# A change to a kernel

A Trainium2 kernel in Tile for eight cores. Each change is traced through the code before it is run; then its result is given, and at the end why.

## The inputs

From the reference program:

~~~python
D_MODEL = 1024
BATCH = 1
SEQ = 1024
DEPTH = 1
CTX_LEN = 256
GRID_W = 64
HEAD_DIM = 64
GQA_HEADS = 8
GQA_KV_HEADS = 2
GQA_GROUP = GQA_HEADS // GQA_KV_HEADS
DIFF_HEADS = 4
DIFF_V_DIM = 2 * HEAD_DIM
MIX_WIDTH = GQA_HEADS * HEAD_DIM + DIFF_HEADS * DIFF_V_DIM
A_Q_COLS = GQA_HEADS * HEAD_DIM
A_KV_COLS = GQA_KV_HEADS * HEAD_DIM
B_QK_COLS = DIFF_HEADS * 2 * HEAD_DIM
B_V_COLS = DIFF_HEADS * DIFF_V_DIM
QKV_COLS = A_Q_COLS + 2 * A_KV_COLS + 2 * B_QK_COLS + B_V_COLS
Q_BLOCK = 128
ROPE_THETA = 10000.0
N_EXPERTS = 32
TOP_K = 4
D_FF = D_MODEL
SWIGLU_ALPHA = 1.702
SWIGLU_LIMIT = 7.0
EXPERT_BLOCK = 128
N_MOD = 6
EPS = 1e-6
kernel_name = 'hybrid_gqa_diffattn_moe_dit_layer'
_drawn_inputs = setup_float32
def setup_float32(seed: int = 0) -> dict:
    key = jax.random.key(0)
    ks = jax.random.split(key, 21)
    f32 = jnp.float32
    nrm = lambda k, shape, s: jax.random.normal(k, shape, f32) * s
    return {
        'x': nrm(ks[0], (BATCH, SEQ, D_MODEL), 1.0),
        'c': nrm(ks[1], (BATCH, D_MODEL), 1.0),
        'ctx': nrm(ks[2], (BATCH, CTX_LEN, D_MODEL), 1.0),
        'c_ctx': nrm(ks[3], (D_MODEL,), 1.0),
        'w_ada': nrm(ks[4], (DEPTH, D_MODEL, N_MOD * D_MODEL), 0.5 * D_MODEL ** -0.5),
        'b_ada': nrm(ks[5], (DEPTH, N_MOD * D_MODEL), 0.02),
        'g_attn': 1.0 + nrm(ks[6], (DEPTH, D_MODEL), 0.05),
        'w_qkv': nrm(ks[7], (DEPTH, D_MODEL, QKV_COLS), D_MODEL ** -0.5),
        'gqa_q_norm': 1.0 + nrm(ks[8], (DEPTH, HEAD_DIM), 0.05),
        'gqa_k_norm': 1.0 + nrm(ks[9], (DEPTH, HEAD_DIM), 0.05),
        'diff_lambda': nrm(ks[10], (DEPTH, 4, HEAD_DIM), 0.1),
        'diff_subln': 1.0 + nrm(ks[11], (DEPTH, DIFF_V_DIM), 0.05),
        'w_o': nrm(ks[12], (DEPTH, MIX_WIDTH, D_MODEL), MIX_WIDTH ** -0.5),
        'g_ffn': 1.0 + nrm(ks[13], (DEPTH, D_MODEL), 0.05),
        'w_router': nrm(ks[14], (DEPTH, D_MODEL, N_EXPERTS), D_MODEL ** -0.5),
        'b_router': nrm(ks[15], (DEPTH, N_EXPERTS), 0.01),
        'w_in': nrm(ks[16], (DEPTH, N_EXPERTS, D_MODEL, 2 * D_FF), D_MODEL ** -0.5),
        'b_in': nrm(ks[17], (DEPTH, N_EXPERTS, 2 * D_FF), 0.02),
        'w_out': nrm(ks[18], (DEPTH, N_EXPERTS, D_FF, D_MODEL), D_FF ** -0.5),
        'b_out': nrm(ks[19], (DEPTH, N_EXPERTS, D_MODEL), 0.02),
        'g_final': 1.0 + nrm(ks[20], (D_MODEL,), 0.05),
    }
def setup_float32(seed=0):
    import zlib
    import numpy as np
    out = dict(_drawn_inputs(seed))
    spreads = {}
    factors = {'g_attn': 5.981,
     'gqa_q_norm': 8.0,
     'gqa_k_norm': 8.0,
     'diff_lambda': 3.655,
     'diff_subln': 3.831,
     'b_router': 21.079,
     'b_in': 23.407,
     'b_out': 29.661,
     'g_ffn': 3.292}
    for name, (base, spread) in spreads.items():
        noise = np.random.default_rng([zlib.crc32(name.encode()), seed]).standard_normal(out[name].shape)
        drawn = base * np.exp(spread * noise) if base else spread * noise
        out[name] = __import__('jax').numpy.asarray(drawn.astype(out[name].dtype))
    for name, factor in factors.items():
        out[name] = (out[name] * factor).astype(out[name].dtype)
    return out
def setup_inputs():
    return {k: jnp.asarray(v).astype(jnp.bfloat16) for k, v in setup_float32(0).items()}
~~~

## The kernel

This version passes the check below. Parts that the changes do not touch are left out, as marked.

~~~python
import math
import numpy as np
import concourse.bass as bass
from concourse import mybir
from concourse.engine_type import EngineType
F32 = mybir.dt.float32
BF = mybir.dt.bfloat16
# ... lines 8 to 20 stand in the diff
        "w_in": (None, ex, None, None),
        "b_in": (None, ex, None),
        "w_out": (None, ex, None, None),
        "b_out": (None, ex, None),
    }
def _tables():
    rows = 1024 // 64
    row = np.repeat(np.arange(rows, dtype=np.float32), 64)
    col = np.tile(np.arange(64, dtype=np.float32), rows)
    inv = 10000.0 ** (-np.arange(16, dtype=np.float32) / 16)
    ang = np.stack([row[:, None] * inv, col[:, None] * inv], axis=1).astype(np.float32)
    cos, sin = np.cos(ang), np.sin(ang)
    c = np.stack([cos, cos], axis=2).reshape(1024, 64)
    s = np.stack([-sin, sin], axis=2).reshape(1024, 64)
    f = lambda a: a.reshape(8, 128, 64).transpose(1, 0, 2).reshape(128, 512)
# ... lines 36 to 50 stand in the diff
def kernel(tc, ins, outs):
    nc = tc.nc
    V, A, P, T, S = nc.vector, nc.scalar, nc.gpsimd, nc.tensor, nc.sync
    out = outs[0]
    x_in, ctx_in = ins["x"][0], ins["ctx"][0]
    w_ada, b_ada, w_qkv = ins["w_ada"][0], ins["b_ada"][0], ins["w_qkv"][0]
    w_in, w_out = ins["w_in"][0], ins["w_out"][0]
# ... lines 58 to 64 stand in the diff
    with tc.sbuf_pool(name="arena", bufs=1) as ar, tc.sbuf_pool(name="sm", bufs=1) as sm, tc.sbuf_pool(
        name="wk", bufs=2
    ) as wk:
        def at(name, shape, dt, off):
            return ar.tile(shape, dt, name=name, tag=name, offset=off)
        x_sb = at("x_sb", [128, 10, 1024], BF, 0)
        xT = at("xT", [128, 8, 1280], FR, 20480)
        wx = at("wx", [128, 8, 448], FR, 61440)
        wcx = at("wcx", [128, 8, 384], FR, 75776)
        wq = at("wq", [128, 8, 448], BF, 88064)
# ... lines 75 to 77 left out
        wa1 = at("wa1", [128, 8, 256], BF, 127488)
        wa2 = at("wa2", [128, 8, 512], BF, 131584)
# ... lines 80 to 82 left out
        vec = sm.tile([18, 128], BF, name="vec")
        vec2 = sm.tile([76, 128], BF, name="vec2")
        gq = sm.tile([128, 2, 64], BF, name="gq")
        idf = sm.tile([128, 128], F32, name="idf")
        xo = sm.tile([128, 1024], BF, name="xo")
        tabs = at("tabs", [128, 2, 8, 64], F32, 139776)
        cst = sm.tile([128, NCST - 128], F32, name="cst")
        dl = sm.tile([128, 4, 64], BF, name="dl")
        subg = sm.tile([128, 128], BF, name="subg")
        brt = sm.tile([128, 32], BF, name="brt")
        wrt = sm.tile([128, 8, 32], BF, name="wrt")
        idb = sm.tile([128, 128], BF, name="idb")
        idr = sm.tile([128, 128], FR, name="idr")
        idh = sm.tile([128, 128], F16, name="idh")
# ... lines 97 to 108 stand in the diff
        vb = sm.tile([128, 10, 129], F16, name="vb")
        lam = sm.tile([128, 1], F32, name="lam")
        ss = sm.tile([128, 10], F32, name="ss")
        rs = sm.tile([128, 10], F32, name="rs")
        mods = sm.tile([128, 8, 5], F32, name="mods")
# ... lines 114 to 121 stand in the diff
        mxb = sm.tile([128, 16 + 128], BF, name="mxb")
        m1x = sm.tile([128, 5], F32, name="m1x")
        def rsqrt(dst, src, n, scale):
            tmp = wk.tile([128, n], F32, name="rsq", tag=f"rsq{n}")
            V.tensor_scalar(tmp[:], src, scale, EPS, op0=ALU.mult, op1=ALU.add)
            P.tensor_tensor(dst, tmp[:], half[:, 0:n], ALU.pow)
        pid = S.partition_id()
        kv = pid // 4
        dh = pid // 2
        wo = at("wo", [128, 8, 1024], BF, 20480)
        rowb = at("rowb", [128, 4, 1024], F32, 36864)
        boutb = at("boutb", [128, 4, 1024], BF, 53248)
# ... lines 134 to 158 stand in the diff
            A.dma_start(out=vec[8:16, :], in_=ins["c_ctx"][:].rearrange("(a b) -> a b", b=128))
            A.dma_start(out=idf[:], in_=cst_d[:, 0:128])
            wa1v = w_ada[:, bass.ds(pid * 256, 256)].rearrange("(k p) c -> p k c", p=128)
            S.dma_start(out=wa1[:, 0:4], in_=wa1v[:, 0:4])
            S.dma_start(out=vec[16:18, :], in_=b_ada[bass.ds(pid * 256, 256)].rearrange("(a b) -> a b", b=128))
            S.dma_start(out=wa1[:, 4:8], in_=wa1v[:, 4:8])
            S.dma_start(out=xo[:], in_=x_in[bass.ds(pid * 128, 128), :])
            A.dma_start(out=x_sb[:, 0:2, :], in_=ctx_in.rearrange("(t p) d -> p t d", p=128))
            wqv = w_qkv.rearrange("(k p) c -> p k c", p=128)
            def wq_load(lo, w, src):
                return S.dma_start(out=wq[:, :, lo : lo + w], in_=wqv[:, :, bass.ds(src, w)])
            wq_load(64, 64, kv * 64 + 512)
            wq_load(192, 64, pid * 64 + 1280)
            S.dma_start(out=vec2[0:8, :], in_=ins["g_attn"][0].rearrange("(a b) -> a b", b=128))
# ... lines 173 to 176 left out
            A.activation(warm[:], warm[:], AF.Exp)
            P.memset(half[:], -0.5)
            P.memset(onesh[:], 1.0)
            P.memset(zt[:], 0.0)
            for c in range(2):
                V.memset(qT[c][64:128, :].bitcast(F32), 0.0)
                P.memset(kT[c][64:128, :].bitcast(F32), 1.0)
            V.tensor_copy(idb[:], idf[:])
            V.tensor_copy(idr[:], idf[:])
            psa = tc.psum_pool(name="psa", bufs=1, reuse_waits="tile")
            pp = psa.__enter__()
            banks = dict(tp=(0, 1), mm=(2, 7), qkv=(3, 4), tq=(5, 6), sp=(0, 2), st=(4, 5), po=(6, 7), pe=(0, 1, 2, 3), a=(7,), b=(0, 1), h=(2, 3), c=(4,))
            turn = {}
            def pt_(name, shape, dt, tag):
                k = turn[tag] = turn.get(tag, -1) + 1
                bk = banks[tag]
                return pp.tile(shape, dt, name=f"{name}_{tag}{k}", tag=f"{name}_{tag}{k}", offset=2048 * bk[k % len(bk)])
            vps = pt_("vps", [128, 18], BF, "tp")
            T.transpose(vps[:], vec[:], idb[0:18, 0:18])
            V.tensor_copy(vc[:], vps[:])
            e1 = sm.tile([128, 16], F32, name="e1")
            A.activation(e1[:], vc[:, 0:16], AF.Exp, scale=-1.0)
            V.tensor_scalar(e1[:], e1[:], 1.0, None, op0=ALU.add)
            V.reciprocal(e1[:], e1[:])
            sf = sm.tile([128, 2, 8], F32, name="sf")
            V.tensor_tensor(sf[:].rearrange("p v k -> p (v k)"), vc[:, 0:16], e1[:], ALU.mult)
            sc4 = sm.tile([128, 8, 4], BF, name="sc4")
# ... lines 204 to 207 left out
            mp = pt_("mp", [128, 2, 4], F32, "mm")
            for i in range(2):
                for k in range(8):
                    T.matmul(mp[:, i, :], wa1[:, k, i * 128 : i * 128 + 128], sc4[:, k, :], start=k == 0, stop=k == 7)
            m1s = sm.tile([128, 2, 4], F32, name="m1s")
            V.tensor_copy(m1s[:], mp[:])
            m1 = m1x[:, 0:4].rearrange("p (a b) -> p a b", a=2)
            V.tensor_tensor(m1, m1s[:, :, 0:2], m1s[:, :, 2:4], ALU.add)
            m1i = V.tensor_tensor(m1, m1, vc[:, 16:18].unsqueeze(2).to_broadcast([128, 2, 2]), ALU.add)
            scr = at("scr", [128, 1024], BF, 95232)
            A.activation(scr[:], xo[:], AF.Square, accum_out=m1x[:, 4:5])
            with tc.collective(replica_groups=GROUPS, shared_outs=[mods[:]], sems=1) as cc:
                inc = cc.remote_dma_broadcast_einops(mods[:], m1x[:], remote_sem=cc.sems[0], repeat="R p i -> S p R i")
                cc.wait_inc(cc.sems[0], inc, acquire=[mods[:]])
# ... lines 222 to 311 left out
            def heads_t(t0, t1, chs):
                n = t1 - t0
                for ch in chs:
# ... lines 315 to 317 left out
                    off = (t0 if ch % 2 else t0 - 2) * 128
# ... lines 319 to 423 left out
            with tc.collective(replica_groups=GROUPS, shared_outs=[modrow_d[:, :]], sems=1) as cc:
                inc = cc.remote_dma_broadcast_einops(
                    modrow_d[:, :], m2r[:], remote_sem=cc.sems[0], repeat="R i p -> S (R i) p"
                )
                cc.wait_inc(cc.sems[0], inc, acquire=[modrow_d[:, :]])
# ... lines 429 to 441 left out
            def row_max(s, j):
                c, h = order[s]
                i = 4 * h + 2 * (j // 3)
                sp = pt_("sp", [128, 1024], F32, "sp")
# ... lines 446 to 456 left out
                else:
# ... lines 458 to 465 left out
                    V.tensor_reduce(
                        mxp[:, c, i : i + 2, 1],
                        sp[:, 0:512].rearrange("p (n f) -> p n f", n=2),
                        axis=AX.X,
# ... lines 470 to 490 left out
            def mix_v(s, i):
# ... lines 492 to 498 left out
                rec = wk.tile([128, 1], F32, name="rec", tag="rec")
                V.reciprocal(rec[:], po[:, dv : dv + 1])
                if s >= 2:
                    V.tensor_scalar(send[c][:, 4 * h + i, :], po[:, 0:dv], rec[:], None, op0=ALU.mult)
                else:
                    late.append((send[c][:, 4 * h + i, :], po[:, 0:dv], rec[:]))
            def scale_out():
                while late:
                    A.mul(*late.pop(0))
            def exchange(c):
                with tc.collective(replica_groups=GROUPS, shared_outs=[recv[c][:]], sems=1) as cc:
                    inc = cc.remote_dma_broadcast_einops(
                        recv[c][:], send[c][:], remote_sem=cc.sems[0], rearrange="R p S f -> S p R f"
                    )
                    cc.wait_inc(cc.sems[0], inc, acquire=[recv[c][:]])
            mix = at("mix", [128, 1024], F16, 167584)
            mixT = at("mixT", [128, 8, 128], F16, 169632)
# ... lines 516 to 519 left out
            A2 = rowb[:, 2, :]
            wrf = sm.tile([128, 8, 32], FR, name="wrf")
            def diff_stats():
                V.scalar_tensor_tensor(dd[:], recv[1][:, 1:8:2, :], lam[:], recv[1][:, 0:8:2, :], op0=ALU.mult, op1=ALU.add)
                V.tensor_tensor(sqd[:], dd[:], dd[:], ALU.mult)
                V.tensor_reduce(s4[:], sqd[:], axis=AX.X, op=ALU.add)
                rsqrt(r4[:], s4[:], 4, 1.0 / 128)
            def diff_mix():
                V.tensor_scalar(r4[:], r4[:], 1.0 - lam_init, None, op0=ALU.mult)
                for hh in range(4):
                    V.scalar_tensor_tensor(
# ... lines 531 to 534 left out
                        op0=ALU.mult,
                        op1=ALU.mult,
                    )
            pieces = [(s, j) for s in range(4) for j in range(6)]
            def more_max(n):
                for _ in range(n):
# ... lines 541 to 547 left out
            rope_a(6)
            more_max(2)
            heads_t(6, 10, (1, 0))
            S.dma_start(out=wo[:], in_=ins["w_o"][0].rearrange("(k p) c -> p k c", p=128))
            S.dma_start(
                out=rowb[:].rearrange("p a b -> p (a b)"),
                in_=modrow_d[:, :].flatten().partition_broadcast(128),
            )
# ... lines 556 to 562 stand in the diff
            set_max(0)
            lam_init = 0.8 - 0.6 * math.exp(0.0)
            for s in range(4):
                for kt in range(10):
                    weigh(s, kt)
                    if s == 0 or kt in (0, 2, 3, 5, 7, 8):
                        more_max(1)
                    if (s, kt) in ((0, 8), (1, 5), (2, 5)):
# ... lines 571 to 575 left out
                    if s == 1 and kt == 8:
                        V.tensor_tensor(lp[:], dl[:, 0:4:2, :], dl[:, 1:4:2, :], ALU.mult)
                        V.tensor_reduce(ls[:], lp[:], axis=AX.X, op=ALU.add)
                        A.activation(ls[:], ls[:], AF.Exp)
                        V.tensor_tensor(lam[:], ls[:, 1:2], ls[:, 0:1], ALU.subtract)
                        V.tensor_scalar(lam[:], lam[:], -lam_init, None, op0=ALU.add)
                    if (s, kt) == (3, 9):
                        diff_stats()
                if s == 2:
                    exchange(1)
                    V.scalar_tensor_tensor(A2, A2, 1.0, gff[:], op0=ALU.add, op1=ALU.mult)
                    P.tensor_copy(wrf[:], wrt[:])
# ... lines 588 to 591 left out
            gtok = sm.tile([128, 8, 4], F32, name="gtok")
            h2 = at("h2", [128, 1024], FR, 154272)
            h2b = [at(f"h2b{n}", [128, 512], BF, 162464 + 1024 * n) for n in range(2)]
            h2T = at("h2T", [128, 8, 128], FR, 158368)
            pws = [pt_(f"pw{n}", [128, 512], F32, "b") for n in range(2)]
            def project_out(kk):
                mt = pt_("mt", [128, 4, 128], F16, "a")
                for k in range(4):
                    kx = 4 * kk + k
                    T.transpose(mt[:, k, :], mix[:, kx * 128 : kx * 128 + 128], idh[:])
                V.tensor_copy(mixT[:, 4 * kk : 4 * kk + 4], mt[:])
                for n in range(2):
                    for k in range(4 * kk, 4 * kk + 4):
                        T.matmul(
# ... lines 606 to 608 left out
            A.copy(mix[:, 0:512].rearrange("p (r f) -> p r f", r=8), recv[0][:])
# ... lines 610 to 614 left out
            for n in range(2):
                sl = slice(n * 512, n * 512 + 512)
                V.tensor_tensor(x1[:, sl], pws[n][:], rowb[:, 0, sl], ALU.mult)
                V.tensor_tensor(x1[:, sl], x1[:, sl], xo[:, sl], ALU.add)
                A.activation(sqx[:, sl], x1[:, sl], AF.Square, accum_out=s1[:, n : n + 1])
            V.tensor_tensor(xa[:, 0:512], x1[:, 0:512], A2[:, 0:512], ALU.mult)
            V.tensor_tensor(s1[:, 0:1], s1[:, 0:1], s1[:, 1:2], ALU.add)
            rsqrt(r1[:], s1[:, 0:1], 1, 1.0 / 1024)
            V.tensor_tensor(xa[:, 512:1024], x1[:, 512:1024], A2[:, 512:1024], ALU.mult)
            lg = pt_("lg", [128, 32], F32, "c")
            for n in range(2):
                sl = slice(n * 512, n * 512 + 512)
                V.scalar_tensor_tensor(h2[:, sl], xa[:, sl], r1[:], rowb[:, 1, sl], op0=ALU.mult, op1=ALU.add)
                A.copy(h2b[n][:], h2[:, sl].bitcast(F32))
            for n in range(2):
                ht = pt_("ht", [128, 4, 128], F32, "h")
                for k in range(4):
                    kx = 4 * n + k
                    T.matmul(ht[:, k, :], h2[:, kx * 128 : kx * 128 + 128], idr[:], start=True, stop=True)
                V.tensor_copy(h2T[:, 4 * n : 4 * n + 4], ht[:])
            for k in range(8):
                T.matmul(lg[:], h2T[:, k, :], wrf[:, k, :], start=k == 0, stop=k == 7)
            def gather_h(n):
                sl = slice(n * 512, n * 512 + 512)
                with tc.collective(replica_groups=GROUPS, shared_outs=[h2_d[:, sl]], sems=1) as cc:
                    inc = cc.remote_dma_broadcast_einops(
                        h2_d[:, sl], h2b[n][:], remote_sem=cc.sems[0], repeat="R p f -> S (R p) f"
                    )
                    cc.wait_inc(cc.sems[0], inc, acquire=[h2_d[:, sl]])
            gather_h(0)
            lgs = sm.tile([128, 32], F32, name="lgs")
            V.tensor_tensor(lgs[:], lg[:], brt[:], ALU.add)
# ... lines 647 to 649 left out
            V.tensor_scalar(ngm[:], m8[:, 0:1], -1.0, None, op0=ALU.mult)
            ex = sm.tile([128, 32], F32, name="ex")
            A.activation(ex[:], lgs[:], AF.Exp, bias=ngm[:])
            gsum = sm.tile([128, 1], F32, name="gsum")
            V.scalar_tensor_tensor(ex[:], lgs[:], m8[:, 3:4], ex[:], op0=ALU.is_ge, op1=ALU.mult, accum_out=gsum[:])
            V.reciprocal(gsum[:], gsum[:])
            V.tensor_scalar(ex[:], ex[:], gsum[:], None, op0=ALU.mult)
            with tc.collective(replica_groups=GROUPS, shared_outs=[gtok[:]], sems=1) as cc:
                inc = cc.remote_dma_broadcast_einops(
                    gtok[:], ex[:], remote_sem=cc.sems[0], rearrange="R p (S e) -> S p R e", sizes=dict(e=4)
                )
# ... lines 661 to 783 stand in the diff
                vcol[:, 12:76].rearrange("p (e g f) -> p e g f", e=4, g=2)[:, :, 1, :],
                1.0,
# ... lines 786 to 837 stand in the diff
~~~

## The check

Each version is built for the chip and then run in the instruction-level simulator with its race detector on. The run must end, and the outputs must be finite and agree with the reference within bounds. A version can fail by a data race, a semaphore race, a deadlock, NaN or inf, wrong values, a read of memory that it has not written, or a refusal by the build. The simulator fills memory that was never written with NaN and refuses most reads of bytes that still belong to an earlier tile. Tile gives a tile its slot at its first write; tiles of one tag take their slots in the order in which the code first writes them, while other ready work may be reordered; a deadlock over slots is found when the kernel is built.

## Change 1, to the kernel above

~~~diff
--- before.py
+++ after.py
@@ -8,13 +8,14 @@
 FR = mybir.dt.float32r
 F16 = mybir.dt.float16
 U32 = mybir.dt.uint32
+I32 = mybir.dt.int32
 ALU = mybir.AluOpType
 AF = mybir.ActivationFunctionType
 AX = mybir.AxisListType
 GROUPS = [list(range(8))]
 EPS = 1e-6
-CAP = 192
-BLKS = [(0, 128), (128, 64)]
+TL = 64
+CAP = 128 + TL
 def input_shard_spec():
     ex = ("core_a", "core_b", "hbm")
     return {
@@ -36,15 +37,24 @@
     return np.concatenate([f(c), f(s)], axis=1).astype(np.float32)
 def _consts():
     p = np.arange(128, dtype=np.float32)[:, None]
+    j = np.tile(np.arange(8, dtype=np.float32)[None, :], (128, 1))
+    one = np.ones_like(p)
+    h, t = p // 64, p % 64
     return np.concatenate(
         [
             np.eye(128, dtype=np.float32),
             np.tile(np.arange(1, CAP + 1, dtype=np.float32)[None, :], (128, 1)),
+            np.triu(np.ones((128, 128), dtype=np.float32)),
             p + 1,
-            1025 + p,
-            1025 + 128 + p,
-            np.tile(np.arange(8, dtype=np.float32)[None, :], (128, 1)),
-            np.triu(np.ones((128, 128), dtype=np.float32)),
+            128 * j,
+            512 * h + t + 64 * j,
+            1024 + p,
+            2 * (1152 + p % TL),
+            one,
+            2 * one,
+            0 * one,
+            (p >= TL) * 1.0,
+            CAP * (j[:, 0:6]),
         ],
         axis=1,
     ).astype(np.float32)
@@ -58,7 +68,7 @@
     b_in, b_out = ins["b_in"][0], ins["b_out"][0]
     tab = nc.inline_tensor(_tables(), name="rope_tab")
     cst_d = nc.inline_tensor(_consts(), name="const_tab")
-    NCST = 128 + CAP + 3 + 8 + 128
+    NCST = 128 + CAP + 128 + 17 + 6 + 6
     modrow_d = nc.dram_tensor("modrow", [32, 128], F32)
     h2_d = nc.dram_tensor("h2all", [1024, 1024], BF)
     y_d = nc.dram_tensor("ypart", [1280, 1024], BF)
@@ -97,12 +107,13 @@
         trih = sm.tile([128, 128], F16, name="trih")
         onesh = sm.tile([128, 128], F16, name="onesh")
         half = sm.tile([128, 32], F32, name="half")
-        zt = sm.tile([128, 1024], BF, name="zt")
+        zt = at("zt", [128, 1024], BF, 121344)
         warm = sm.tile([128, 1], F32, name="warm")
         iota1 = cst[:, 0:CAP]
-        pcol = cst[:, CAP : 1 + CAP]
-        trash = [cst[:, 1 + CAP : 2 + CAP], cst[:, 2 + CAP : 3 + CAP]]
-        jrow = cst[:, 3 + CAP : 11 + CAP]
+        C0 = CAP + 128
+        pcol, jcol, rcol = cst[:, C0 : C0 + 1], cst[:, C0 + 1 : C0 + 9], cst[:, C0 + 9 : C0 + 17]
+        spare, mulc, hadd = cst[:, C0 + 17 : C0 + 19], cst[:, C0 + 19 : C0 + 21], cst[:, C0 + 21 : C0 + 23]
+        capr = cst[:, C0 + 23 : C0 + 29]
         vcol = sm.tile([128, 76], F32, name="vcol")
         vc = sm.tile([128, 18], F32, name="vc")
         va = sm.tile([128, 10, 65], F16, name="va")
@@ -114,8 +125,8 @@
         m2r = sm.tile([4, 128], F32, name="m2r")
         av = sm.tile([128, 2, 8], F32, name="av")
         shh = sm.tile([128, 2, 8], F16, name="shh")
-        bx = sm.tile([128, 448], F32, name="bx")
-        bc = sm.tile([128, 384], F32, name="bc")
+        bx = at("bx", [128, 448], F32, 123392)
+        bc = at("bc", [128, 384], F32, 125184)
         s2 = sm.tile([128, 10, 2], F32, name="s2")
         r2 = sm.tile([128, 10, 2], F32, name="r2")
         mxp = sm.tile([128, 2, 8, 2], F32, name="mxp")
@@ -134,25 +145,19 @@
         x1 = at("x1", [128, 1024], F32, 61440)
         gff = at("gff", [128, 1024], BF, 65536)
         gfi = at("gfi", [128, 1024], BF, 67584)
-        chunks = []
-        def wchunk(e, kind, h):
-            i = len(chunks)
-            ct = at(f"wc{i}", [128, 8, 512] if kind < 2 else [128, 4, 1024], BF, 69632 + 8192 * (i % 10))
+        chunks = {}
+        def wsrc(e, kind, h):
             if kind < 2:
-                src = w_in[e, :, kind * 1024 + h * 512 : kind * 1024 + h * 512 + 512].rearrange("(k p) c -> p k c", p=128)
-            else:
-                src = w_out[e, h * 512 : h * 512 + 512, :].rearrange("(k p) c -> p k c", p=128)
-            S.dma_start(out=ct[:], in_=src)
-            chunks.append(ct)
-            return ct
-        def load_expert(e):
-            d = {}
-            for h in range(2):
-                d[0, h] = wchunk(e, 0, h)
-                d[1, h] = wchunk(e, 1, h)
-            d[2, 0] = wchunk(e, 2, 0)
-            d[2, 1] = wchunk(e, 2, 1)
-            return d
+                return w_in[e, :, kind * 1024 + h * 512 : kind * 1024 + h * 512 + 512].rearrange("(k p) c -> p k c", p=128)
+            return w_out[e, h * 512 : h * 512 + 512, :].rearrange("(k p) c -> p k c", p=128)
+        def wshape(kind):
+            return [128, 8, 512] if kind < 2 else [128, 4, 1024]
+        wlist = [(e, kind, h) for e in range(4) for kind, h in ((0, 0), (1, 0), (0, 1), (1, 1), (2, 0), (2, 1))]
+        def load_weights(i0, i1):
+            for i in range(i0, i1):
+                e, kind, h = wlist[i]
+                chunks[wlist[i]] = at(f"wc{i}", wshape(kind), BF, 69632 + 8192 * (i % 10))
+                S.dma_start(out=chunks[wlist[i]][:], in_=wsrc(e, kind, h))
         ORDER = {EngineType.PE, EngineType.Activation, EngineType.DVE, EngineType.SP}
         with tc.manual_schedule(engines=ORDER):
             S.dma_start(out=vec[0:8, :], in_=ins["c"][0].rearrange("(a b) -> a b", b=128))
@@ -556,7 +561,7 @@
             S.dma_start(out=gff[:], in_=ins["g_ffn"][0].partition_broadcast(128))
             S.dma_start(out=gfi[:], in_=ins["g_final"][:].partition_broadcast(128))
             S.dma_start(out=boutb[:], in_=b_out.partition_broadcast(128))
-            wts = [load_expert(0)]
+            load_weights(0, 10)
             more_max(2)
             lp = sm.tile([128, 2, 64], F32, name="lp")
             ls = sm.tile([128, 2], F32, name="ls")
@@ -661,123 +666,6 @@
                 cc.wait_inc(cc.sems[0], inc, acquire=[gtok[:]])
             gather_h(1)
             psa.__exit__(None, None, None)
-            ptok = sm.tile([128, 8, 4], F32, name="ptok")
-            iota_h = sm.tile([128, CAP], F16, name="iota_h")
-            P.tensor_copy(iota_h[:], iota1)
-            mskh = sm.tile([128, 8, 4], F16, name="mskh")
-            meta = sm.tile([128, 8, 4, 3], F16, name="meta")
-            P.tensor_copy(trih[:], cst[:, 11 + CAP : 139 + CAP])
-            P.tensor_copy(meta[:, :, :, 0], pcol.unsqueeze(2).to_broadcast([128, 8, 4]))
-            P.tensor_copy(meta[:, :, :, 1], jrow.unsqueeze(2).to_broadcast([128, 8, 4]))
-            with tc.psum_pool(name="ps4", bufs=1, reuse_waits="tile") as pp:
-                V.tensor_scalar(mskh[:], gtok[:], 0.0, None, op0=ALU.is_gt)
-                V.tensor_copy(meta[:, :, :, 2], gtok[:])
-                cp = pp.tile([128, 8, 4], F32, name="cp")
-                T.matmul(cp[:], trih[:], mskh[:], start=True, stop=False)
-                for j in range(7):
-                    T.matmul(
-                        cp[:, j + 1 : 8, :],
-                        onesh[:],
-                        mskh[:, j : j + 1, :].to_broadcast([128, 7 - j, 4]),
-                        start=False,
-                        stop=j == 6,
-                    )
-                V.tensor_tensor(ptok[:], cp[:], mskh[:], ALU.mult)
-        wts += [load_expert(e) for e in range(1, 4)]
-        with tc.psum_pool(name="ps5", bufs=2, reuse_waits="tile") as pp, tc.psum_pool(
-            name="ps5b", bufs=3, reuse_waits="tile"
-        ) as pf:
-            nslot = [0]
-            def ew(name, shape, dt, off):
-                nslot[0] += 1
-                return at(f"{name}_{nslot[0]}", shape, dt, off)
-            def dispatch(e):
-                b = e % 2
-                base = 154272 if b else 0
-                sh = ew("S", [128, 8, CAP], F16, base)
-                for j in range(8):
-                    V.tensor_scalar(sh[:, j, :], iota_h[:], ptok[:, j, e : e + 1], None, op0=ALU.is_equal)
-                r = []
-                for bi, (b0, bn) in enumerate(BLKS):
-                    mpp = pp.tile([128, 3], F32, name="mpp", tag="mpp")
-                    for j in range(8):
-                        T.matmul(mpp[0:bn, :], sh[:, j, b0 : b0 + bn], meta[:, j, e, :], start=j == 0, stop=j == 7)
-                    ms = wk.tile([128, 3], F32, name="ms", tag=f"ms{bi}")
-                    V.tensor_copy(ms[0:bn], mpp[0:bn])
-                    idf_ = wk.tile([128, 2], F32, name="idx_f", tag=f"idxf{bi}")
-                    V.scalar_tensor_tensor(
-                        idf_[0:bn, 0:1], ms[0:bn, 1:2], 128.0, ms[0:bn, 0:1], op0=ALU.mult, op1=ALU.add
-                    )
-                    ig = wk.tile([128, 1], U32, name="ig", tag=f"ig{bi}")
-                    V.tensor_scalar(ig[0:bn], idf_[0:bn, 0:1], -1.0, 0.0, op0=ALU.add, op1=ALU.max)
-                    xg = ew("xg", [128, 1024], BF, base + 3072 + 2048 * bi)
-                    P.indirect_dma_start(
-                        out=xg[0:bn, :],
-                        out_offset=None,
-                        in_=h2_d[:, :],
-                        in_offset=bass.IndirectOffsetOnAxis(ap=ig[0:bn, 0:1], axis=0),
-                    )
-                    V.scalar_tensor_tensor(
-                        idf_[0:bn, 1:2], ms[0:bn, 0:1], 0.0, trash[bi][0:bn], op0=ALU.is_equal, op1=ALU.mult
-                    )
-                    isx = wk.tile([128, 1], U32, name="isx", tag=f"isx{bi}")
-                    V.scalar_tensor_tensor(
-                        isx[0:bn], idf_[0:bn, 0:1], -1.0, idf_[0:bn, 1:2], op0=ALU.add, op1=ALU.add
-                    )
-                    r.append((ms, isx, xg))
-                return base, r
-            def ffn(e, wt, disp):
-                base, r = disp
-                xgT = ew("xgT", [128, 8, CAP], BF, base + 7168)
-                for kk in range(2):
-                    tpx = pp.tile([128, 4, CAP], BF, name="tpx", tag="tpx")
-                    for k in range(4):
-                        for bi, (b0, bn) in enumerate(BLKS):
-                            kx = kk * 4 + k
-                            T.transpose(tpx[:, k, b0 : b0 + bn], r[bi][2][0:bn, kx * 128 : kx * 128 + 128], idb[0:bn, 0:bn])
-                    (A.copy if kk else V.tensor_copy)(xgT[:, kk * 4 : kk * 4 + 4, :], tpx[:])
-                act = ew("act", [128, 8, CAP], BF, base + 10240)
-                for f in range(8):
-                    h, fo = f // 4, (f % 4) * 128
-                    hp = pf.tile([128, 2, CAP], F32, name="hp", tag="hp")
-                    for gl in range(2):
-                        for k in range(8):
-                            T.matmul(
-                                hp[:, gl, :], wt[gl, h][:, k, fo : fo + 128], xgT[:, k, :], start=k == 0, stop=k == 7
-                            )
-                    xgl = wk.tile([128, CAP], F32, name="xgl")
-                    V.tensor_scalar(
-                        xgl[:], hp[:, 0, :], vcol[:, 12 + e * 16 + f : 13 + e * 16 + f], 7.0, op0=ALU.add, op1=ALU.min
-                    )
-                    xl = wk.tile([128, CAP], F32, name="xl")
-                    V.tensor_scalar(xl[:], hp[:, 1, :], bl1[:, e * 8 + f : e * 8 + f + 1], 8.0, op0=ALU.add, op1=ALU.min)
-                    th = wk.tile([128, CAP], F32, name="th")
-                    A.activation(th[:], xgl[:], AF.Tanh, scale=0.851)
-                    tt = wk.tile([128, CAP], F32, name="tt")
-                    V.scalar_tensor_tensor(tt[:], th[:], 1.0, xgl[:], op0=ALU.add, op1=ALU.mult)
-                    V.scalar_tensor_tensor(act[:, f, :], xl[:], -6.0, tt[:], op0=ALU.max, op1=ALU.mult)
-                for bi, (b0, bn) in enumerate(BLKS):
-                    ms, isx, _ = r[bi]
-                    ys = ew("ys", [128, 1024], F32, 20480 + 4096 * bi)
-                    yb = ew("yb", [128, 1024], BF, 28672 + 2048 * bi)
-                    for n in range(2):
-                        sl = slice(n * 512, n * 512 + 512)
-                        yp = pp.tile([128, 512], F32, name="yp", tag="mpp")
-                        for f in range(8):
-                            T.matmul(
-                                yp[0:bn, :], act[:, f, b0 : b0 + bn], wt[2, f // 4][:, f % 4, sl], start=f == 0, stop=f == 7
-                            )
-                        V.scalar_tensor_tensor(
-                            ys[0:bn, sl], yp[0:bn, :], 0.5, boutb[0:bn, e, sl], op0=ALU.mult, op1=ALU.add
-                        )
-                        A.mul(yb[0:bn, sl], ys[0:bn, sl], ms[0:bn, 2:3])
-                    P.indirect_dma_start(
-                        out=y_d[:, :],
-                        out_offset=bass.IndirectOffsetOnAxis(ap=isx[0:bn, 0:1], axis=0),
-                        in_=yb[0:bn, :],
-                        in_offset=None,
-                        compute_op=ALU.add,
-                    )
             bl1 = sm.tile([128, 32], F32, name="bl1")
             V.tensor_scalar(
                 bl1[:].rearrange("p (e f) -> p e f", e=4),
@@ -786,52 +674,279 @@
                 None,
                 op0=ALU.add,
             )
-            disp = dispatch(0)
+            ptok = sm.tile([128, 8, 4], F32, name="ptok")
+            ptok2 = sm.tile([128, 8, 4], F32, name="ptok2")
+            mskh = sm.tile([128, 9, 4], F16, name="mskh")
+            P.memset(mskh[:, 8, :], 0.0)
+            meta = sm.tile([128, 8, 4, 4], F16, name="meta")
+            iota_h = sm.tile([128, CAP + TL], F16, name="iota_h")
+            nrf = sm.tile([128, 1], F32, name="nrf")
+            nri = sm.tile([128, 1], I32, name="nri")
+            cnt = sm.tile([128, 4], F32, name="cnt")
+            cmp6 = sm.tile([128, 6], F32, name="cmp6")
+            P.tensor_copy(iota_h[:, 0:CAP], iota1)
+            P.tensor_copy(iota_h[:, CAP : CAP + TL], iota1[:, 128:CAP])
+            P.tensor_copy(trih[:], cst[:, CAP : CAP + 128])
+            P.tensor_copy(meta[:, :, :, 0], pcol.unsqueeze(2).to_broadcast([128, 8, 4]))
+            P.tensor_copy(meta[:, :, :, 1], jcol.unsqueeze(2).to_broadcast([128, 8, 4]))
+            P.tensor_copy(meta[:, :, :, 3], rcol.unsqueeze(2).to_broadcast([128, 8, 4]))
+            psm = tc.psum_pool(name="psm", bufs=1, reuse_waits="tile")
+            pp = psm.__enter__()
+            mbanks = dict(hp=(0, 1, 2), yp=(3, 4), tx=(5, 6), mp=(7,))
+            mturn = {}
+            def pm_(name, shape, dt, tag):
+                k = mturn[tag] = mturn.get(tag, -1) + 1
+                bk = mbanks[tag]
+                return pp.tile(shape, dt, name=f"{name}m{k}", tag=f"{name}m{k}", offset=2048 * bk[k % len(bk)])
+            V.tensor_scalar(mskh[:, 0:8, :], gtok[:], 0.0, None, op0=ALU.is_gt)
+            V.tensor_copy(meta[:, :, :, 2], gtok[:])
+            cp = pm_("cp", [128, 9, 4], F32, "mp")
+            T.matmul(cp[:], trih[:], mskh[:], start=True, stop=False)
+            for j in range(8):
+                T.matmul(
+                    cp[:, j + 1 : 9, :],
+                    onesh[:],
+                    mskh[:, j : j + 1, :].to_broadcast([128, 8 - j, 4]),
+                    start=False,
+                    stop=j == 7,
+                )
+            V.tensor_tensor(ptok[:], cp[:, 0:8, :], mskh[:, 0:8, :], ALU.mult)
+            V.tensor_copy(cnt[:], cp[:, 8, :])
+            uid = [0]
+            mode = ["m"]
+            def ew(name, shape, dt, off):
+                uid[0] += 1
+                return at(f"{name}_{uid[0]}", shape, dt, off)
+            def slots(e, pt, base):
+                sh = ew("S", [128, 8, CAP + TL], F16, base)
+                for j in range(8):
+                    V.tensor_scalar(sh[:, j, :], iota_h[:], pt[:, j, e : e + 1], None, op0=ALU.is_equal)
+                return sh
+            def gather(e, sh, base):
+                mpp = pm_("mpp", [128, 2, 4], F32, "mp")
+                for j in range(8):
+                    T.matmul(mpp[:, 0, :], sh[:, j, 0:128], meta[:, j, e, :], start=j == 0, stop=j == 7)
+                for j in range(8):
+                    T.matmul(
+                        mpp[0 : 2 * TL, 1, :],
+                        sh[:, j, 128 : 128 + 2 * TL],
+                        meta[:, j, e, :],
+                        start=j == 0,
+                        stop=j == 7,
+                    )
+                ms = wk.tile([128, 2, 4], F32, name="ms", tag=mode[0] + "ms")
+                V.tensor_copy(ms[:, 0], mpp[:, 0]) if 2 * TL < 128 else V.tensor_copy(ms[:], mpp[:])
+                if 2 * TL < 128:
+                    V.memset(ms[:, 1], 0.0)
+                    V.tensor_copy(ms[0 : 2 * TL, 1], mpp[0 : 2 * TL, 1])
+                gi = wk.tile([128, 2], F32, name="gi", tag=mode[0] + "gi")
+                V.tensor_tensor(gi[:], ms[:, :, 0], ms[:, :, 1], ALU.add)
+                ig = wk.tile([128, 2], U32, name="ig", tag=mode[0] + "ig")
+                V.tensor_scalar(ig[:], gi[:], -1.0, 0.0, op0=ALU.add, op1=ALU.max)
+                xg = []
+                for b, n in ((0, 128), (1, TL)):
+                    xg.append(ew("xg", [128, 1024], BF, base + 4096 + 2048 * b))
+                    P.indirect_dma_start(
+                        out=xg[b][0:n, :],
+                        out_offset=None,
+                        in_=h2_d[:, :],
+                        in_offset=bass.IndirectOffsetOnAxis(ap=ig[0:n, b : b + 1], axis=0),
+                    )
+                un = wk.tile([128, 2], F32, name="un", tag=mode[0] + "un")
+                V.scalar_tensor_tensor(un[:], ms[:, :, 0], 0.0, spare, op0=ALU.is_equal, op1=ALU.mult)
+                rw = wk.tile([128, 2], F32, name="rw", tag=mode[0] + "rw")
+                V.tensor_tensor(rw[:], ms[:, :, 3], mulc, ALU.mult)
+                V.tensor_tensor(rw[:], rw[:], un[:], ALU.add)
+                isx = wk.tile([128, 2], U32, name="isx", tag=mode[0] + "isx")
+                V.tensor_tensor(isx[:], rw[:], hadd, ALU.add)
+                return ms, isx, xg
+            def columns(xg, base):
+                xgT = ew("xgT", [128, 8, CAP], BF, base + 8192)
+                for kk in range(2):
+                    tpx = pm_("tpx", [128, 4, CAP], BF, "tx")
+                    for b, n in ((0, 128), (1, TL)):
+                        for k in range(4):
+                            kx = kk * 4 + k
+                            T.transpose(
+                                tpx[:, k, 128 * b : 128 * b + n], xg[b][0:n, kx * 128 : kx * 128 + 128], idb[0:n, 0:n]
+                            )
+                    (A.copy if kk else V.tensor_copy)(xgT[:, kk * 4 : kk * 4 + 4, :], tpx[:])
+                return xgT
+            def hidden(e, f, getw, xgT, act):
+                h, fo = f // 4, (f % 4) * 128
+                hp = pm_("hp", [128, 2, CAP], F32, "hp")
+                for gl in range(2):
+                    w = getw(gl, h)
+                    for k in range(8):
+                        T.matmul(hp[:, gl, :], w[:, k, fo : fo + 128], xgT[:, k, :], start=k == 0, stop=k == 7)
+                xgl = wk.tile([128, CAP], F32, name="xgl")
+                V.tensor_scalar(
+                    xgl[:], hp[:, 0, :], vcol[:, 12 + e * 16 + f : 13 + e * 16 + f], 7.0, op0=ALU.add, op1=ALU.min
+                )
+                th = wk.tile([128, CAP], F32, name="th")
+                A.activation(th[:], xgl[:], AF.Tanh, scale=0.851)
+                xl = wk.tile([128, CAP], F32, name="xl")
+                V.tensor_scalar(xl[:], hp[:, 1, :], bl1[:, e * 8 + f : e * 8 + f + 1], 8.0, op0=ALU.add, op1=ALU.min)
+                tt = wk.tile([128, CAP], F32, name="tt")
+                V.scalar_tensor_tensor(tt[:], th[:], 1.0, xgl[:], op0=ALU.add, op1=ALU.mult)
+                V.scalar_tensor_tensor(act[:, f, :], xl[:], -6.0, tt[:], op0=ALU.max, op1=ALU.mult)
+            def scatter(view, idx, src):
+                P.indirect_dma_start(
+                    out=view,
+                    out_offset=bass.IndirectOffsetOnAxis(ap=idx, axis=0),
+                    in_=src,
+                    in_offset=None,
+                    compute_op=ALU.add,
+                )
+            def out_main(e, getw, act, d):
+                ms, isx, _ = d
+                yb = ew("yb", [128, 1024], BF, 18432)
+                for n in range(2):
+                    sl = slice(n * 512, n * 512 + 512)
+                    yp = pm_("yp", [128, 512], F32, "yp")
+                    for f in range(8):
+                        T.matmul(yp[:], act[:, f, 0:128], getw(2, f // 4)[:, f % 4, sl], start=f == 0, stop=f == 7)
+                    ys = ew("ys", [128, 512], F32, 14336 + 2048 * n)
+                    V.scalar_tensor_tensor(ys[:], yp[:], 0.5, boutb[:, e, sl], op0=ALU.mult, op1=ALU.add)
+                    A.mul(yb[:, sl], ys[:], ms[:, 0, 2:3])
+                scatter(y_d[:, :], isx[:, 0:1], yb[:])
+            def out_tail(e, getw, act, d):
+                ms, isx, _ = d
+                yp = pm_("yp", [128, 512], F32, "yp")
+                for f in range(8):
+                    for n in range(2):
+                        T.matmul(
+                            yp[n * TL : n * TL + TL, :],
+                            act[:, f, 128:CAP],
+                            getw(2, f // 4)[:, f % 4, n * 512 : n * 512 + 512],
+                            start=f == 0,
+                            stop=f == 7,
+                            tile_position=(0, n * TL),
+                        )
+                ys = ew("ys", [128, 512], F32, 14336)
+                yb = ew("yb", [128, 512], BF, 20480)
+                for n in range(2):
+                    q = slice(n * TL, n * TL + TL)
+                    V.scalar_tensor_tensor(
+                        ys[q, :], yp[q, :], 0.5, boutb[q, e, n * 512 : n * 512 + 512], op0=ALU.mult, op1=ALU.add
+                    )
+                m = 2 * TL
+                A.mul(yb[0:m, :], ys[0:m, :], ms[0:m, 1, 2:3])
+                scatter(y_d[:, :].rearrange("r (h f) -> (r h) f", h=2), isx[0:m, 1:2], yb[0:m, :])
+            x1c = [sm.tile([128, 512], F32, name=f"x1c{c}") for c in range(2)]
+            gt2c = sm.tile([128, 512], F32, name="gt2c")
+            gfc = sm.tile([128, 512], BF, name="gfc")
+            pair = sm.tile([128, 128], F32, name="pair")
+            for h in range(2):
+                q, sl = slice(64 * h, 64 * h + 64), slice(512 * h, 512 * h + 512)
+                P.tensor_copy(gt2c[q, :], rowb[q, 3, sl])
+                P.tensor_copy(gfc[q, :], gfi[q, sl])
+                P.tensor_tensor(pair[:, 64 * h : 64 * h + 64], idf[:, 0:64], idf[:, 64:128], ALU.add)
+            sh0 = slots(0, ptok, 0)
+            d = gather(0, sh0, 0)
+            V.tensor_reduce(nrf[:], cnt[:], axis=AX.X, op=ALU.max)
+            V.tensor_scalar(cmp6[:], capr, nrf[:], None, op0=ALU.is_lt)
+            V.tensor_reduce(nrf[:], cmp6[:], axis=AX.X, op=ALU.add)
+            V.tensor_copy(nri[:], nrf[:])
+            V.tensor_copy(ptok2[:], ptok[:])
+            nr = nc.values_load(nri[0:1, 0:1], min_val=0, max_val=6)
+            mode[0] = "x"
+            with tc.If(nr > 1):
+                with tc.For_i(1, nr):
+                    V.tensor_scalar(ptok2[:], ptok2[:], -float(CAP), None, op0=ALU.add)
+                    for e in range(4):
+                        cur = {}
+                        def getw(kind, h):
+                            if (kind, h) not in cur:
+                                if (kind, h) != (1, h) and kind < 2 or (kind, h) == (2, 0):
+                                    cur.clear()
+                                w = ew("wf", wshape(kind), BF, 21504 + 8192 * (kind % 2 if kind < 2 else h))
+                                S.dma_start(out=w[:], in_=wsrc(e, kind, h))
+                                cur[kind, h] = w
+                            return cur[kind, h]
+                        b2 = 154272
+                        d2 = gather(e, slots(e, ptok2, b2), b2)
+                        x2 = columns(d2[2], b2)
+                        act = ew("act", [128, 8, CAP], BF, b2 + 11264)
+                        for f in range(8):
+                            hidden(e, f, getw, x2, act)
+                        out_main(e, getw, act, d2)
+                        out_tail(e, getw, act, d2)
+            mode[0] = "m"
+            load_weights(10, 24)
+            xgT = columns(d[2], 0)
             for e in range(4):
-                nxt = dispatch(e + 1) if e < 3 else None
-                ffn(e, wts[e], disp)
-                disp = nxt
-        sq9 = at("sq9", [128, 1024], F32, 0)
-        s9 = sm.tile([128, 2], F32, name="s9")
-        with tc.psum_pool(name="ps6", bufs=2, reuse_waits="tile") as pp:
-            yrs = [at(f"yr{n}", [128, 8, 512], BF, 20480 + 8192 * n) for n in range(2)]
+                base = 154272 if e % 2 else 0
+                nb = 0 if e % 2 else 154272
+                def getw(kind, h):
+                    return chunks[e, kind, h]
+                act = ew("act", [128, 8, CAP], BF, base + 11264)
+                for f in range(8):
+                    hidden(e, f, getw, xgT, act)
+                    if f == 2 and e < 3:
+                        sh0 = slots(e + 1, ptok, nb)
+                    if f == 4 and e < 3:
+                        dn = gather(e + 1, sh0, nb)
+                    if f == 6 and e == 0:
+                        for c in range(2):
+                            for h in range(2):
+                                A.dma_start(
+                                    out=x1c[c][64 * h : 64 * h + 64, :],
+                                    in_=x1[64 * c : 64 * c + 64, 512 * h : 512 * h + 512],
+                                )
+                if e == 3:
+                    out_tail(e, getw, act, d)
+                    out_main(e, getw, act, d)
+                else:
+                    out_main(e, getw, act, d)
+                    xgT = columns(dn[2], nb)
+                    out_tail(e, getw, act, d)
+                    d = dn
+            psm.__exit__(None, None, None)
+            pst = tc.psum_pool(name="pst", bufs=2, reuse_waits="tile")
+            pp = pst.__enter__()
+            yrs = [at(f"yr{c}", [128, 8, 512], BF, 20480 + 8192 * c) for c in range(2)]
+            obs = [at(f"ob{c}", [128, 512], BF, 8192 + 1024 * c) for c in range(2)]
+            fins = [at(f"fin{c}", [128, 8, 512], BF, 36864 + 8192 * c) for c in range(2)]
+            s9 = sm.tile([128, 2], F32, name="s9")
+            r9 = sm.tile([128, 2], F32, name="r9")
             with tc.collective(replica_groups=GROUPS, shared_outs=[y[:] for y in yrs], sems=2) as cc:
-                incs = [
-                    cc.remote_dma_broadcast_einops(
-                        yrs[n][:],
-                        y_d[0:1024, n * 512 : n * 512 + 512],
-                        remote_sem=cc.sems[n],
-                        rearrange="R (S p) f -> S p R f",
-                        sizes=dict(p=128),
-                    )
-                    for n in range(2)
-                ]
-                for n in range(2):
-                    cc.wait_inc(cc.sems[n], incs[n], acquire=[yrs[n][:]])
-            for n in range(2):
-                sl = slice(n * 512, n * 512 + 512)
+                incs = []
+                for c in range(2):
+                    incs.append(
+                        sum(
+                            cc.remote_dma_broadcast_einops(
+                                yrs[c][64 * h : 64 * h + 64],
+                                y_d[512 * c : 512 * c + 512, 512 * h : 512 * h + 512],
+                                remote_sem=cc.sems[c],
+                                rearrange="R (S t) f -> S t R f",
+                                sizes=dict(t=64),
+                            )
+                            for h in range(2)
+                        )
+                    )
+                for c in range(2):
+                    cc.wait_inc(cc.sems[c], incs[c], acquire=[yrs[c][:]])
+            for c in range(2):
                 yf = pp.tile([128, 512], F32, name="yf", tag="yf")
                 for r in range(8):
-                    T.matmul(yf[:], idb[:], yrs[n][:, r, :], start=r == 0, stop=r == 7)
-                yt = at(f"yt{n}", [128, 512], F32, 8192 + 2048 * n)
-                V.tensor_tensor(yt[:], yf[:], rowb[:, 3, sl], ALU.mult)
-                V.tensor_tensor(x1[:, sl], x1[:, sl], yt[:], ALU.add)
-                A.activation(sq9[:, sl], x1[:, sl], AF.Square, accum_out=s9[:, n : n + 1])
-            V.tensor_tensor(s9[:, 0:1], s9[:, 0:1], s9[:, 1:2], ALU.add)
-            r9 = sm.tile([128, 1], F32, name="r9")
-            rsqrt(r9[:], s9[:, 0:1], 1, 1.0 / 1024)
-            obs = [at(f"ob{n}", [128, 512], BF, 4096 + 1024 * n) for n in range(2)]
-            fins = [at(f"fin{n}", [128, 8, 512], BF, 36864 + 8192 * n) for n in range(2)]
-            for n in range(2):
-                sl = slice(n * 512, n * 512 + 512)
-                V.scalar_tensor_tensor(obs[n][:], x1[:, sl], r9[:], gfi[:, sl], op0=ALU.mult, op1=ALU.mult)
-        with tc.collective(replica_groups=GROUPS, shared_outs=[y[:] for y in fins], sems=2) as cc:
-            incs = [
-                cc.remote_dma_broadcast_einops(fins[n][:], obs[n][:], remote_sem=cc.sems[n], repeat="R p f -> S p R f")
-                for n in range(2)
-            ]
-            for n in range(2):
-                cc.wait_inc(cc.sems[n], incs[n], acquire=[fins[n][:]])
-        for n in range(2):
-            sl = slice(n * 512, n * 512 + 512)
-            (S, A)[n].dma_start(out=out[0].rearrange("(r p) d -> p r d", p=128)[:, :, sl], in_=fins[n][:])
+                    T.matmul(yf[:], idb[:], yrs[c][:, r, :], start=r == 0, stop=r == 7)
+                yt = at(f"yt{c}", [128, 512], F32, 2048 * c)
+                V.tensor_tensor(yt[:], yf[:], gt2c[:], ALU.mult)
+                V.tensor_tensor(x1c[c][:], x1c[c][:], yt[:], ALU.add)
+                sq = at(f"sq{c}", [128, 512], F32, 4096 + 2048 * c)
+                A.activation(sq[:], x1c[c][:], AF.Square, accum_out=s9[:, c : c + 1])
+                sp = pp.tile([128, 1], F32, name="sp9", tag="sp9")
+                T.matmul(sp[:], pair[:], s9[:, c : c + 1], start=True, stop=True)
+                rsqrt(r9[:, c : c + 1], sp[:], 1, 1.0 / 1024)
+                V.scalar_tensor_tensor(obs[c][:], x1c[c][:], r9[:, c : c + 1], gfc[:], op0=ALU.mult, op1=ALU.mult)
+                with tc.collective(replica_groups=GROUPS, shared_outs=[fins[c][:]], sems=1) as cc:
+                    inc = cc.remote_dma_broadcast_einops(
+                        fins[c][:], obs[c][:], remote_sem=cc.sems[0], repeat="R p f -> S p R f"
+                    )
+                    cc.wait_inc(cc.sems[0], inc, acquire=[fins[c][:]])
+            ov = out[0].rearrange("(r c t) (h f) -> c h t r f", c=2, t=64, h=2)
+            for c in range(2):
+                for h in range(2):
+                    (S, A)[h].dma_start(out=ov[c, h], in_=fins[c][64 * h : 64 * h + 64])
+            pst.__exit__(None, None, None)
~~~

### Trace

1. The hunks in order.
 - Head: `I32`, `TL = 64`, `CAP = 128 + TL` (192 as before).
 - `_consts`, `NCST`, column names: new table layout.
 - `zt`, `bx`, `bc`: from `sm` to arena bytes 121344, 123392, 125184.
 - `load_weights`: ten chunks early (was six), fourteen later.
 - Routing: ninth column in `mskh`/`cp`, four columns in `meta`, 256 in `iota_h`.
 - PSUM pool `psm`: hp 0-2, yp 3-4, tx 5-6, mp 7.
 - `gather`/`columns`/`hidden`/`out_main`/`out_tail`: a 64-row tail computed in two column halves.
 - `tc.If(nr > 1)` with `For_i(1, nr)`: overflow rounds.
 - End: `x1c`, `gt2c`, `gfc`, `pair`, and `yrs`/`fins` split by token half.

2. Constants. After the identity: iota 0..191, triangle 192..319, C0 = 320. Then `p + 1` takes 1, `128 * j` 8, `rcol` 8, spare 2, mulc 2, hadd 2, capr 6: 29. `NCST` adds 17 + 6 + 6 = 29. The slices end at C0 + 29. Agrees, and `trih` reads `CAP : CAP + 128`, the triangle.

3. Arena moves. `zt` 121344..123392, `bx` ..125184, `bc` ..126720, below `wa1` at 127488. Chunk 6 spans 118784..126976, so it covers all three; chunk 8 covers part of `wa2` and `tabs`; chunk 9 ends at 151552. Can the early load hit live bytes or stall SP? Tile orders an overlapping first write behind the earlier tile's release. `rope_a(6)` stands before the load. The lines that read `zt`, and several arena offsets (75-77, 80-82), are left out; nothing printed makes a later SP instruction the one that frees these bytes. No fault is shown.

4. Space. `sm` loses 2048 + 1792 + 1536 = 5376 bytes. It gains `x1c` 4096, `gt2c` 2048, `gfc` 1024, `pair` 512 and about 500 small bytes. The net is near 3 KB; the full total cannot be formed because allocations are left out.

5. Counting. `mskh[:, 8, :]` is set to zero by P, columns 0..7 by V. The first matmul covers all nine columns of `cp` with `start=True`. j=0 adds to 1..8, j=3 to 4..8, j=7 to column 8 alone. Column 8 is therefore the expert's count on every partition. `cmp6` counts how many of 0,192,...,960 are below the maximum: count 192 gives 1, 193 gives 2, 1024 gives 6. That matches `max_val=6`.

6. Slots and indices. `iota_h` is 1..192 and then 129..192, so S columns 128..255 hold the tail twice. `mpp[:, 1, :]` follows a finished group in the same bank. Does its `start` damage the first? The Trainium skill's PSUM page says the flag clears bits, not data, and the first group adds nothing afterwards. Closed.
 Token 128j+p yields `gi - 1 = 128j + p`. Row 3 is 512(p//64) + 64j + p%64, at most 1023, exact in F16. Main index: that row, or 1024+p if unused. Tail index: 2·row + half; unused is at most 2·1215 + 1 = 2431, below 2560. Rows within one scatter are distinct. Unused slots gather h2 row 0 and carry gate 0, so they add finite zeros.

7. Buffers at one base: S 4096 bytes, `xg` to 8192, `xgT` to 11264, `act` to 14336. Shared: `ys` 14336..18432, `yb` to 20480, tail `yb` to 21504. The two bases alternate, so e+1's S and `xg` never touch e's. Tags such as `mms` have two slots: e and e+1 are live together, and e is read for the last time by `out_tail(e)` and its scatter, before gather(e+2) in program order. P is outside `ORDER`, so it can finish that scatter. No cycle.

8. `out_tail`: group n=0 writes partitions 0..63 and n=1 writes 64..127 of one bank, interleaved over f with a start each. Does the second start destroy the first sum? The Trainium skill's PSUM page gives the zero region as bank × written quadrants and calls groups in different quadrants independent. `tile_position=(0, n * TL)` matches the output's start partition, 0 or 64. The vector operands for a half all start on the same partition. Closed.

9. Transposes: `tpx` is [128,4,192] BF, 1536 bytes; `hp` is 1536; `yp` 2048. Each fits a bank.

10. Overflow loop. `getw` for f=0: loads (0,0), (1,0). At f=4, (0,1) clears the dictionary and (1,1) joins it. `out_main` asks for (2,0), clears, then (2,1); n=1 and the tail find both cached. `wf` covers 21504..37888, which reaches 1024 bytes into `rowb` at 36864. Is `rowb` still needed? Its last use is the `gt2c` copies from row 3, written before the If; the end reads `gt2c`. Closed. Base 154272 is free, since `d` sits at base 0. `ptok2` drops by 192 per round; unrouted zeros go negative and match no iota. `x` tags keep loop tiles off expert 0's live metadata. With no more than 192 tokens per expert the body is skipped.

11. Later weights. Chunk 10 shares bytes with chunk 0, whose readers come later on PE. SP waits there, but the next work needing SP is the final store: loads for `x1c` go on ACT. Chunk 23 waits for chunk 13 (expert 2), whose readers need only earlier chunks. The chain advances; the order in SP is harmless.

12. End. `x1c[c]` partition 64h+t holds x1 row 64c+t, columns 512h on. `yrs[c]` takes y rows 512c+64S+t, columns 512h: exactly step 6's mapping for token 128S+64c+t. Each semaphore is awaited for the sum of its two broadcasts. `pair[k,m]` is 1 when k and m agree modulo 64, so the matmul joins both halves' squares. `gt2c` and `gfc` use the same half layout. `ov[c, h]` is [64, 8, 512], as is its `fins` slice.

13. End buffers: `yt` 0..4096, `sq` to 8192, `ob` to 10240; `yrs` 20480..36864 reuses tail `yb`, whose scatter also precedes the `y_d` read. `fins` 36864..53248 replaces dead `rowb` and stops at `boutb`. The PSUM pool `pst` takes four banks.

14. Weighing. The riskiest access is `wf` over `rowb`, closed by the earlier `gt2c` copies; next is the interleaved tail accumulation, closed by separate quadrants. What remains open is builder behaviour for the If inside manual order and the left-out arena offsets. The forecast is a pass.

Verdict before the run: it passes the check (chance of passing: 73 in 100).

### Result

The version passed the check.

## Why change 1 passed

A near version deadlocked:

~~~text
concourse.bass_interp.DeadlockException: Deadlock detected!
Tile ms_1476 (needed by I-1436, BassTileConditionalBlock from kernel.py::851) is waiting for a slot of tag 'ms' (without tag= or offset=, a tile's tag is its name) of pool 'wk' (bufs=2); only 1 of that tag's slots is held (by ms_1396), but this control-flow block can't start until as many are free as its body uses.
If the tiles on a line above must be live at the same time, raise bufs= for their tag or give some of them another tag.
Core 0, ins I-2819, InstDMACopy from kernel.py::160 deadlocked waiting for instruction I-1436, BassTileConditionalBlock from kernel.py::851 to start in instruction I-2819
[cut]
~~~

From that version to this one (the hunks that bear on the fault; 2 others are left out):

~~~diff
--- before.py
+++ after.py
@@ -710,7 +711,8 @@
                     stop=j == 7,
                 )
-            V.tensor_tensor(ptok[:], cp[:, 0:8, :], mskh[:], ALU.mult)
+            V.tensor_tensor(ptok[:], cp[:, 0:8, :], mskh[:, 0:8, :], ALU.mult)
             V.tensor_copy(cnt[:], cp[:, 8, :])
             uid = [0]
+            mode = ["m"]
             def ew(name, shape, dt, off):
                 uid[0] += 1
@@ -733,12 +735,12 @@
                         stop=j == 7,
                     )
-                ms = wk.tile([128, 2, 4], F32, name="ms")
+                ms = wk.tile([128, 2, 4], F32, name="ms", tag=mode[0] + "ms")
                 V.tensor_copy(ms[:, 0], mpp[:, 0]) if 2 * TL < 128 else V.tensor_copy(ms[:], mpp[:])
                 if 2 * TL < 128:
                     V.memset(ms[:, 1], 0.0)
                     V.tensor_copy(ms[0 : 2 * TL, 1], mpp[0 : 2 * TL, 1])
-                gi = wk.tile([128, 2], F32, name="gi")
+                gi = wk.tile([128, 2], F32, name="gi", tag=mode[0] + "gi")
                 V.tensor_tensor(gi[:], ms[:, :, 0], ms[:, :, 1], ALU.add)
-                ig = wk.tile([128, 2], U32, name="ig")
+                ig = wk.tile([128, 2], U32, name="ig", tag=mode[0] + "ig")
                 V.tensor_scalar(ig[:], gi[:], -1.0, 0.0, op0=ALU.add, op1=ALU.max)
                 xg = []
@@ -751,10 +753,10 @@
                         in_offset=bass.IndirectOffsetOnAxis(ap=ig[0:n, b : b + 1], axis=0),
                     )
-                un = wk.tile([128, 2], F32, name="un")
+                un = wk.tile([128, 2], F32, name="un", tag=mode[0] + "un")
                 V.scalar_tensor_tensor(un[:], ms[:, :, 0], 0.0, spare, op0=ALU.is_equal, op1=ALU.mult)
-                rw = wk.tile([128, 2], F32, name="rw")
+                rw = wk.tile([128, 2], F32, name="rw", tag=mode[0] + "rw")
                 V.tensor_tensor(rw[:], ms[:, :, 3], mulc, ALU.mult)
                 V.tensor_tensor(rw[:], rw[:], un[:], ALU.add)
-                isx = wk.tile([128, 2], U32, name="isx")
+                isx = wk.tile([128, 2], U32, name="isx", tag=mode[0] + "isx")
                 V.tensor_tensor(isx[:], rw[:], hadd, ALU.add)
                 return ms, isx, xg
@@ -849,4 +851,5 @@
             V.tensor_copy(ptok2[:], ptok[:])
             nr = nc.values_load(nri[0:1, 0:1], min_val=0, max_val=6)
+            mode[0] = "x"
             with tc.If(nr > 1):
                 with tc.For_i(1, nr):
@@ -870,4 +873,5 @@
                         out_main(e, getw, act, d2)
                         out_tail(e, getw, act, d2)
+            mode[0] = "m"
             load_weights(10, 24)
             xgT = columns(d[2], 0)
~~~

The easiest place to break was the overflow block. `d = gather(0, sh0, 0)` runs before `tc.If(nr > 1)`, and its `ms` and `isx` are read after the block, by `out_main(e, getw, act, d)` and `out_tail`. So expert 0's metadata stays live across the whole conditional.

The rule comes from the message: a control-flow block "can't start until as many are free as its body uses". Pool `wk` has `bufs=2`. In the near version the gathers inside and outside the block shared tag `ms`. One slot was held by `ms_1396`. In the printed code only `gather` makes an `ms`, and `gather(0, sh0, 0)` is the only call before the block, so this is expert 0's tile; it could be released only by work after the block. The block needed more free slots than the one left, so the build found a cycle. No program results, and nothing reaches a chip.

The line that prevents it is `mode[0] = "x"` before the block, with `tag=mode[0] + "ms"` and the same for `gi`, `ig`, `un`, `rw`, `isx`. The body then draws on `xms` and its siblings, of which nothing is held at entry; `mode[0] = "m"` follows the block. `isx` is also live across it; the message names only `ms`.

The near diff also replaces `mskh[:]` by `mskh[:, 0:8, :]` in the `ptok` product, so `mskh` had eight columns before; the lines that widen it are not printed, and what that change alone would do was not run.

The trace in hindsight. The forecast was right. The deciding sentence is in step 10: "`x` tags keep loop tiles off expert 0's live metadata." It names the separation but not the slot rule for a control-flow block, so the deadlock it prevents was not worked out; step 14 ranked `wf` over `rowb` as riskiest instead.

One claim of step 11 is unsupported: "the next work needing SP is the final store". The `yrs` and `fins` exchanges come before it, and the code does not print their issuing engine, so that claim was a guess. The recounts of the constants (29), the arena offsets and the index maps hold.

Steps 3 and 4 rested on left-out lines; the pass settles their build and space doubts, and step 14's doubt about the If.

To carry over. When a conditional or loop body in Tile uses a tag that a tile live across the block also uses, count the slots free at entry against what the body needs, or check that the body has its own tags.
